# A change to a kernel

A Trainium2 kernel in Tile. Each change is traced through the code before it is run; then its result is given, and at the end why.

## The inputs

From the reference program:

~~~python
D_MODEL = 1024
BATCH = 1
SEQ = 512
DEPTH = 1
HEAD_DIM = 64
N_HEADS_A = 8
N_HEADS_B = 8
N_HEADS = N_HEADS_A + N_HEADS_B
D_A = N_HEADS_A * HEAD_DIM
D_B = N_HEADS_B * HEAD_DIM
D_MIX = D_A + D_B
N_IDX_HEADS = 4
IDX_DIM = 64
TOPK_MAX = 256
DIL_PATTERNS = ((128, 1), (512, 4), (2048, 16))
BLOCK = 128
N_BUCKETS = 32
MAX_DISTANCE = 128
EPS = 1e-6
SPLITS = (D_A, D_A, D_A, D_A, N_IDX_HEADS * IDX_DIM, IDX_DIM, N_IDX_HEADS, D_B, D_B, D_B, D_B)
D_IN = sum(SPLITS)
SSD_EXPAND = 2
SSD_D_INNER = SSD_EXPAND * D_MODEL
SSD_HEAD_DIM = 64
SSD_HEADS = SSD_D_INNER // SSD_HEAD_DIM
SSD_GROUPS = 4
SSD_HEADS_PER_GROUP = SSD_HEADS // SSD_GROUPS
SSD_STATE = 128
SSD_CONV = 4
SSD_CHUNK = 128
SSD_CONV_CH = SSD_D_INNER + 2 * SSD_GROUPS * SSD_STATE
SSD_DT_MIN = 0.001
SSD_DT_MAX = 0.1
DA_HEAD_DIM = 64
DA_HEADS = D_MODEL // (2 * DA_HEAD_DIM)
DA_V_DIM = 2 * DA_HEAD_DIM
DA_WIDTH = DA_HEADS * 2 * DA_HEAD_DIM
Q_BLOCK = 128
N_BRANCH = 2
D_FF = 2816
def setup_inputs(seed=0):
    out = dict(first_inputs(seed))
    for name, value in second_inputs(seed + 1).items():
        if name != "x":
            out[name + "_2"] = value
    return out
def setup_inputs(seed=0):
    import zlib
    import numpy as np
    out = dict(_drawn_inputs(seed))
    spreads = {}
    factors = {'norm_gain': 4.105,
     'rel_bias': 4.439,
     'q_norm_a': 8.0,
     'k_norm_a': 8.0,
     'q_norm_b': 8.0,
     'k_norm_b': 8.0,
     'gate_b_2': 64.0,
     'ssd_conv_b_2': 32.168,
     'ssd_D_2': 23.624,
     'da_lambda_q1_2': 64.0,
     'da_lambda_k1_2': 25.416,
     'da_lambda_q2_2': 168.808,
     'ffn2_post_g_2': 27.281,
     'ffn1_pre_g_2': 8.0,
     'ffn1_post_g_2': 8.0,
     'mix_pre_g_2': 7.894,
     'ssd_dt_bias_2': 6.747,
     'ssd_A_log_2': 8.0,
     'ssd_norm_g_2': 8.0,
     'da_subln_g_2': 8.0,
     'mix_post_g_2': 8.0,
     'ffn2_pre_g_2': 5.05}
    for name, (base, spread) in spreads.items():
        noise = np.random.default_rng([zlib.crc32(name.encode()), seed]).standard_normal(out[name].shape)
        drawn = base * np.exp(spread * noise) if base else spread * noise
        out[name] = __import__('jax').numpy.asarray(drawn.astype(out[name].dtype))
    for name, factor in factors.items():
        out[name] = (out[name] * factor).astype(out[name].dtype)
    return out
~~~

## The kernel

This version passes the check below. Parts that the changes do not touch are left out, as marked.

~~~python
import math
from contextlib import ExitStack
import numpy as np
import concourse.bass as bass
import concourse.tile as tile
from concourse import mybir
from concourse.masks import make_identity
F32 = mybir.dt.float32
F32R = mybir.dt.float32r
I32 = mybir.dt.int32
AF = mybir.ActivationFunctionType
ALU = mybir.AluOpType
PSUM = bass.MemoryType.PSUM
DRAM = bass.MemoryType.DRAM
P = 128
S = 512
NT = S // P
D = 1024
KD = D // P
EPS = 1e-6
BIG = 1e30
N_BUCKETS = 32
TOPK = 128
DIL_PATTERNS = ((128, 1), (512, 4), (2048, 16))
NREV = 640
HALVES = (slice(0, S // 2), slice(S // 2, S))
DT_ORDER = (7, 3, 2, 5, 4, 0, 1, 6)
def f(ap):
    return ap.bitcast(F32)
def merge(*streams):
    live = [[0, n, g] for g, n in streams if g is not None]
    while live:
        x = min(live, key=lambda x: x[0] / max(x[1], 1))
        try:
            next(x[2])
            x[0] += 1
        except StopIteration:
            live.remove(x)
def seq(*streams):
    def run():
        for g, _ in streams:
            yield from g
    return run(), sum(n for _, n in streams)
def take(gen, n):
    def run():
        for _ in range(n):
            next(gen, None)
            yield
    return run(), n
class Net:
    def __init__(self, ctx, tc, a):
        self.tc, self.nc, self.a = tc, tc.nc, a
        pool = lambda name, bufs, **k: ctx.enter_context(tc.tile_pool(name=name, bufs=bufs, **k))
# ... lines 54 to 63 left out
        self.idn = self.con.tile([P, P], F32, name="idn")
        make_identity(nc, self.idn)
        self.ones = self.con.tile([P, P], F32, name="ones")
        nc.vector.memset(self.ones, 1.0)
    def defer(self, n, fn):
        self.later.append([n, fn])
    def tick(self):
        for x in self.later:
            x[0] -= 1
        while self.later and self.later[0][0] <= 0:
            self.later.pop(0)[1]()
    def flush(self):
        while self.later:
            self.later.pop(0)[1]()
    def nm(self, s):
        self.n += 1
        return f"{s}_{self.n}"
    def U(self, name, dt=F32):
        return self.up.tile([P, S], dt, name=self.nm(name), tag="u")
    def st(self, name, n, dt=F32):
        assert n <= 32
        t = self.small.tile([P, 32], dt, name=self.nm(name), tag="st", bufs=40)
        return t[:, :n]
    BANKS = {"mm": 3, "s": 2, "t": 2, "o": 1}
    def bank(self, tag):
        return self.ps.tile([P, S], F32, name=self.nm("ps_" + tag), tag=tag, bufs=self.BANKS[tag])
    def dense_banks(self, n):
        out = []
        for _ in range(n):
            out.append(self.bank(self.dense[self.nd % len(self.dense)]))
            self.nd += 1
        return out
    def rsqrt(self, v, n, name):
        nc = self.nc
        y, t = self.st(name + "y", n), self.st(name + "t", n)
        yi = y.bitcast(I32)
        nc.vector.tensor_scalar(yi, v.bitcast(I32), 1, None, op0=ALU.logical_shift_right)
        nc.vector.tensor_scalar(yi, yi, -1, 0x5F3759DF, op0=ALU.mult, op1=ALU.add)
        for _ in range(3):
            nc.vector.scalar_tensor_tensor(t, y, -0.5, y, op0=ALU.mult, op1=ALU.mult)
            nc.vector.tensor_tensor(t, t, v, op=ALU.mult)
            nc.vector.scalar_tensor_tensor(y, t, 1.5, y, op0=ALU.add, op1=ALU.mult)
        return y
    def bcast_cols(self, col, b):
        for c in range(col.shape[1]):
            self.nc.tensor.matmul(b[:, c * P:(c + 1) * P], col[:, c:c + 1].to_broadcast([P, P]), self.idn,
                                  start=True, stop=True)
    def rstd_feat(self, sq, name):
        nc = self.nc
        n = sq.shape[1] // P
        p = self.bank("t")
        for c in range(n):
            nc.tensor.matmul(p[:, c:c + 1], sq[:, c * P:(c + 1) * P], self.ones[:, 0:1], start=True, stop=True)
        v = self.st(name + "v", n)
        nc.vector.tensor_scalar(v, p[:, :n], 1.0 / D, EPS, op0=ALU.mult, op1=ALU.add)
        return self.rsqrt(v, n, name)
    def split(self, src, name, scale=None, out=None):
        nc = self.nc
        hi, lo = out or (self.U(name + "h", F32R), self.U(name + "l", F32R))
        if scale is None:
            nc.scalar.copy(hi, src)
            nc.vector.tensor_tensor(lo, src, f(hi), op=ALU.subtract)
        else:
            nc.scalar.activation(hi, src, AF.Copy, scale=scale)
            nc.vector.scalar_tensor_tensor(lo, src, scale, f(hi), op0=ALU.mult, op1=ALU.subtract)
        return hi, lo
    def wload(self, W, k0, nk, c0, w):
        nc = self.nc
        view = lambda t: t.rearrange("p (k m) -> p k m", m=P if w <= P else 256)[:, :nk, :w]
        raw = view(self.wp.tile([P, 1024], F32, name=self.nm("wr"), tag="wr", bufs=5))
        hi = view(self.wp.tile([P, 1024], F32R, name=self.nm("wh"), tag="wh", bufs=4))
        lo = view(self.wp.tile([P, 1024], F32R, name=self.nm("wl"), tag="wl", bufs=4))
        src = W[k0 * P:(k0 + nk) * P, c0:c0 + w]
        nc.sync.dma_start(raw, src.rearrange("(k p) m -> p k m", p=P))
        nc.scalar.copy(hi, raw)
        nc.vector.tensor_tensor(lo, raw, f(hi), op=ALU.subtract)
        return [(hi[:, k], lo[:, k]) for k in range(nk)]
    def mm3(self, p, ah, al, bh, bl, first, last):
        nc = self.nc
        nc.tensor.matmul(p, ah, bh, start=first, stop=False)
        nc.tensor.matmul(p, ah, bl, start=False, stop=False)
        nc.tensor.matmul(p, al, bh, start=False, stop=last)
    def feat_group(self, jobs, xs, k0=0, order=None, halves=False):
        nk = len(xs)
        step = 8 if max(job[2] for job in jobs) <= P else 4
        cols = [(i, j, min(P, w - j)) for i, (_, _, w, _, _) in enumerate(jobs) for j in range(0, w, P)]
        order = order or tuple(range(nk))
        pieces = {}
        def sweep(cs):
            n = cs.stop - cs.start
            banks = self.dense_banks(len(cols))
            for x, kk in enumerate(order):
                c = kk // step
                if c not in pieces:
                    kc = c * step
                    pieces[c] = [self.wload(W, k0 + kc, min(step, nk - kc), c0, w) for W, c0, w, _, _ in jobs]
                for (i, j, m), b in zip(cols, banks):
                    wh, wl = pieces[c][i][kk % step]
                    self.mm3(b[:m, :n], wh[:, j:j + m], wl[:, j:j + m], *(z[:, cs] for z in xs[kk]),
                             kk == order[0], kk == order[-1])
                if x % 2:
                    self.tick()
                    yield
            for (i, j, m), b in zip(cols, banks):
                jobs[i][3](jobs[i][4] + j // P, b[:m, :n], cs)
            self.tick()
            yield
        if halves:
            return [(sweep(cs), nk // 2 + 1) for cs in HALVES]
        return sweep(slice(0, S)), nk // 2 + 1
    def feat(self, W, xs, c0, ncols, evac, k0=0, wide=1, order=None, first=0):
        groups = [self.feat_group([(W, c0 + cg + c, min(256, ncols - cg - c), evac, first + (cg + c) // P)
                                   for c in range(0, min(256 * wide, ncols - cg), 256)], xs, k0, order)
                  for cg in range(0, ncols, 256 * wide)]
        return seq(*groups)
    def tok(self, W, xs, c0, ncols, evac):
        nk = len(xs)
        def run():
            for cg in range(0, ncols, 256):
                ws = self.wload(W, 0, 4, c0 + cg, 256) + self.wload(W, 4, 4, c0 + cg, 256)
                for t in range(NT):
                    b = self.dense_banks(1)[0][:, :256]
                    for k in range(nk):
                        xh, xl = (z[:, t * P:(t + 1) * P] for z in xs[k])
                        self.mm3(b, xh, xl, *ws[k], k == 0, k == nk - 1)
                    evac(cg // 256, t, b)
                    self.tick()
                    yield
        return run(), ncols // 256 * NT
    def load_vectors(self):
# ... lines 194 to 196 left out
        for name in ("norm_gain", "ffn1_pre_g_2", "ffn1_post_g_2", "mix_pre_g_2", "gate_b_2", "ssd_conv_b_2",
                     "ssd_norm_g_2", "da_subln_g_2", "mix_post_g_2", "ffn2_pre_g_2", "ffn2_post_g_2"):
            k = a[name].shape[1] // P
            rows.append((a[name][0].rearrange("(k p) -> k p", p=P), n, k))
            self.cols[name] = (0, n, k)
            n += k
        conv = [(a["ssd_conv_w_2"][0, j].rearrange("(k p) -> k p", p=P), 24 * j, 24) for j in range(4)]
        self.vecs = []
        for i, rs in enumerate((rows, conv)):
            m = rs[-1][1] + rs[-1][2]
            raw = self.con.tile([P, P], F32, name=f"vraw{i}")
# ... lines 208 to 211 left out
            v = self.con.tile([P, m], F32, name=f"vec{i}")
            nc.vector.tensor_copy(v, t)
            self.vecs.append(v)
    def gvec(self, name):
        i, o, k = self.cols[name]
        return self.vecs[i][:, o:o + k]
    def silu_feat(self, psum, rb, name):
        nc = self.nc
        z, th = self.U(name + "z"), self.U(name + "t")
        nc.vector.scalar_tensor_tensor(z, psum, 0.5, rb, op0=ALU.mult, op1=ALU.mult)
        nc.scalar.activation(th, z, AF.Tanh)
        nc.vector.scalar_tensor_tensor(z, th, 1.0, z, op0=ALU.add, op1=ALU.mult)
        return z
    def probs(self, q, k, qb, toe, L, nmax, den):
        nc = self.nc
        nk = (qb + 1) * P
        s = self.bank("s")[:, :nk]
        nc.tensor.matmul(s, q[:, qb * P:(qb + 1) * P], k[:, :nk], start=True, stop=True)
        nc.vector.tensor_tensor_reduce(out=L, in0=s, in1=toe, scale=-1.0, scalar=3.0e38, op0=ALU.add, op1=ALU.min,
                                       accum_out=nmax)
        nc.scalar.activation(L, L, AF.Exp, bias=nmax, scale=-1.0, accum_out=den)
    def softmax_part(self, s, bias, L, nmax, den):
        nc = self.nc
        nc.vector.tensor_tensor_reduce(out=L, in0=s, in1=bias, scale=-1.0, scalar=3.0e38, op0=ALU.add, op1=ALU.min,
                                       accum_out=nmax)
        nc.scalar.activation(L, L, AF.Exp, bias=nmax, scale=-1.0, accum_out=den)
    def to_pt(self, L, qb, alt):
        nc = self.nc
        pt = self.U("pt")
        b = self.bank("t")
        for kb in range(qb + 1):
            nc.tensor.transpose(b[:, kb * P:(kb + 1) * P], L[:, kb * P:(kb + 1) * P], self.idn)
        nk = (qb + 1) * P
        (nc.scalar.copy if alt else nc.vector.tensor_copy)(pt[:, :nk], b[:, :nk])
        return pt
    def qk_norm_proj(self, xs, rcol, c0, name, gain=None):
# ... lines 248 to 250 left out
        def evac(cg, t, b):
# ... lines 252 to 258 left out
            sq = self.U(name + "sq")[:, :256]
            nc.gpsimd.tensor_tensor(sq, raw, raw, op=ALU.mult)
            nc.vector.tensor_reduce(raws["ssq"][:, t * 4:(t + 1) * 4], sq.rearrange("p (h d) -> p h d", d=64),
                                    axis=mybir.AxisListType.X, op=ALU.add)
# ... lines 263 to 267 left out
            for tt in range(NT):
                w = raws[tt].rearrange("p (h d) -> p h d", d=64)
                nc.gpsimd.tensor_tensor(w, w, r[:, tt * 4:(tt + 1) * 4].unsqueeze(2).to_broadcast([P, 4, 64]),
                                        op=ALU.mult)
            for j in range(2):
# ... lines 273 to 275 left out
                if gain is None:
                    nc.vector.tensor_copy(out[cg * 2 + j], tb)
                else:
                    nc.scalar.activation(out[cg * 2 + j], tb, AF.Copy, scale=gain)
        return out, self.tok(self.a["w_in"][0], xs, c0, 512, evac)
    def v_proj(self, W, xs, rcol, c0, ncols, name):
        nc = self.nc
        out = [[self.U(name) for _ in range(ncols // S)] for _ in range(NT)]
        def evac(cg, t, b):
            o = out[t][cg // 2][:, (cg % 2) * 256:(cg % 2 + 1) * 256]
            nc.scalar.activation(o, b, AF.Copy, scale=rcol[:, t:t + 1])
        return out, self.tok(W, xs, c0, ncols, evac)
    def load_x(self):
        nc, a = self.nc, self.a
        self.res = [self.U(f"res{i}") for i in range(KD)]
        ssq = self.st("xssq", 2 * NT)
        for c in range(NT):
            xt = [self.U(f"xt{h}") for h in range(2)]
            for h in range(2):
                (nc.sync if h else nc.scalar).dma_start(xt[h], a["x"][0, c * P:(c + 1) * P, h * S:(h + 1) * S])
            for g in range(2):
                p = self.bank("mm")
                for j in range(4):
                    nc.tensor.transpose(p[:, j * P:(j + 1) * P], xt[g][:, j * P:(j + 1) * P], self.idn)
                for j in range(4):
                    o, i = self.res[g * 4 + j][:, c * P:(c + 1) * P], p[:, j * P:(j + 1) * P]
                    (nc.vector.tensor_copy if j % 2 else nc.scalar.copy)(o, i)
                sq = self.U("xsq")
                nc.scalar.activation(sq, xt[g], AF.Square, accum_out=ssq[:, 2 * c + g:2 * c + g + 1])
# ... lines 305 to 309 left out
    def toeplitz(self):
        nc, a = self.nc, self.a
        rb = self.con.tile([N_BUCKETS, 16], F32, name="relb")
        nc.sync.dma_start(rb, a["rel_bias"])
        tv = self.dram.tile([16, NREV], F32, name="tv")
# ... lines 315 to 324 left out
        for g in (2, 3, 0, 1):
            t = self.dram.tile([4, P, NREV], F32, name=f"tvs{g}")
            src = bass.AP(tensor=tv.tensor, offset=tv.offset + g * 4 * NREV, ap=[[NREV, 4], [0, P], [1, NREV]])
            nc.sync.dma_start(t, src)
            self.tvs.append((g, t))
        self.tvs = dict(self.tvs)
    def toe(self, h, nk):
        t = self.up.tile([P, S], F32, name=self.nm("toe"), tag="toe", bufs=3)[:, :nk]
        tv = self.tvs[h // 4]
        src = bass.AP(tensor=tv.tensor, offset=tv.offset + (h % 4) * P * NREV + P - 1 + S - nk,
                      ap=[[NREV - 1, P], [1, nk]])
        self.nc.sync.dma_start(t, src)
        return t
    def index_scores(self, qi, ki, wt, scores):
        nc = self.nc
        def run():
            for qb in range(1, NT):
                nk = (qb + 1) * P
                sc = self.U(f"score{qb}")[:, :nk]
                for h in range(4):
# ... lines 345 to 349 left out
                    if h == 0:
                        nc.vector.tensor_scalar(sc, s, 0.0, w, op0=ALU.max, op1=ALU.mult)
                    else:
                        r = self.U("relu")[:, :nk]
                        nc.scalar.activation(r, s, AF.Relu)
                        nc.vector.scalar_tensor_tensor(sc, r, w, sc, op0=ALU.mult, op1=ALU.add)
                    yield
                nc.gpsimd.affine_select(out=sc[:, nk - P:], in_=sc[:, nk - P:], pattern=[[-1, P]], base=0,
                                        channel_multiplier=1, compare_op=ALU.is_ge, fill=-3.0e38)
                scores.append(sc)
        return run(), 12
    def topk(self, scores, masks):
        nc = self.nc
        def run():
            for qb in range(1, NT):
# ... lines 365 to 367 left out
                for it in range(TOPK // 8):
                    m8 = self.small.tile([P, 8], F32, name=self.nm("m8"), tag="m8", bufs=2)
# ... lines 370 to 375 left out
                nc.vector.tensor_scalar(mk, mk, 1.0, BIG, op0=ALU.subtract, op1=ALU.mult)
                masks.append(mk)
        return run(), 3 * TOPK // 8
    def attend(self, qT, kT, v, h0, masks, name, out):
# ... lines 380 to 382 left out
        def scores(u):
            qb, h = units[u]
            nk = (qb + 1) * P
            if h == 0:
                den[qb] = self.st(name + "den", 8), self.st(name + "nmx", 8)
            bm = self.toe(h0 + h, nk)
            if masks[qb] is not None:
                nc.gpsimd.tensor_tensor(bm, masks[qb], bm, op=ALU.add)
            L[u] = self.U(name + "p")[:, :nk]
            off = 64 * (h % 2)
            self.probs(qT[h // 2][off:off + 64], kT[h // 2][off:off + 64], qb, bm, L[u],
                       den[qb][1][:, h:h + 1], den[qb][0][:, h:h + 1])
        def transposes(u):
            pts[u] = self.to_pt(L.pop(u), units[u][0], u % 2)
        def values(u):
# ... lines 398 to 404 left out
            if h == 7:
                rden = self.st(name + "rd", 8)
                nc.vector.reciprocal(rden, den[qb][0])
                ot = self.U(name + "ot")
                nc.vector.tensor_tensor(ot.rearrange("p (h d) -> p h d", d=64), o[qb].rearrange("p (h d) -> p h d", d=64),
                                        rden.unsqueeze(2).to_broadcast([P, 8, 64]), op=ALU.mult)
                tb = self.bank("t")
                for j in range(4):
                    nc.tensor.transpose(tb[:, j * P:(j + 1) * P], ot[:, j * P:(j + 1) * P], self.idn)
                r = self.U(name + "oT")
                nc.scalar.copy(r, tb)
                out.append(r)
        def run():
            n = len(units)
            for i in range(n + 3):
                if i < n:
                    scores(i)
                if 0 <= i - 2 < n:
                    transposes(i - 2)
                if 0 <= i - 3 < n:
                    values(i - 3)
                yield
        return run(), len(units) + 3
    def gate_mix(self, oT, sz, name):
        out = []
        for j in range(4):
            m = self.U(name)
            for qb in range(NT):
                qs = slice(qb * P, (qb + 1) * P)
                self.nc.vector.tensor_tensor(m[:, qs], oT[qb][:, j * P:(j + 1) * P], sz[j][:, qs], op=ALU.mult)
            out.append(self.split(m, name))
        return out
    def keep_res(self):
        self.kept = self.dram.tile([D, S], F32, name=self.nm("kept"))
        for i in range(KD):
            self.nc.sync.dma_start(self.kept[i * P:(i + 1) * P], self.res[i])
        self.res = None
    def load_res(self):
        self.res = [self.U("res") for i in range(KD)]
        for i in range(KD):
            self.nc.sync.dma_start(self.res[i], self.kept[i * P:(i + 1) * P])
    def block1(self, after):
        nc, a = self.nc, self.a
        W = a["w_in"][0]
        rcol = self.load_x()
        self.load_vectors()
        ng = self.gvec("norm_gain")
        xs = [self.split(self.res[i], f"x{i}", ng[:, i:i + 1]) for i in range(KD)]
        self.keep_res()
        gq = {}
        for s in "ab":
            g = self.con.tile([P, 2], F32, name="gqk" + s)
            for j, n in enumerate(("q_norm_", "k_norm_")):
                for h in range(2):
                    nc.sync.dma_start(g[h * 64:(h + 1) * 64, j:j + 1], a[n + s][0].unsqueeze(1))
            o = self.con.tile([P, 1], F32, name="gq" + s)
            nc.vector.tensor_scalar(o, g[:, 0:1], g[:, 1:2], 0.125, op0=ALU.mult, op1=ALU.mult)
            gq[s] = o
        rb = self.U("rb")
        tb = self.bank("t")
        self.bcast_cols(rcol, tb)
        nc.scalar.copy(rb, tb)
        qi = [self.U("qi") for _ in range(2)]
        ki, wi = self.U("ki"), self.U("wi")
        def evac_ki(m, b, cs):
            nc.vector.tensor_tensor(ki[0:64], b[0:64], rb[0:64], op=ALU.mult)
            nc.vector.tensor_copy(ki[64:128], ki[0:64])
            nc.scalar.copy(wi[64:68], b[64:68])
        self.dense = ["mm", "mm", "mm", "s"]
        merge(self.feat_group([(W, 2048, 256, lambda m, b, cs: nc.scalar.copy(qi[m], b), 0),
                               (W, 2304, 68, evac_ki, 0)], xs))
        self.dense = ["mm"]
        self.toeplitz()
        tb = self.bank("t")
        for c in range(NT):
            nc.tensor.transpose(tb[:, c * 4:(c + 1) * 4], wi[64:68, c * P:(c + 1) * P], self.idn[64:68, 64:68])
        wt = self.con.tile([P, 16], F32, name="wt")
        nc.vector.tensor_copy(wt, tb[:, :16])
        masks, scores = [None], [None]
        kT, dk = self.qk_norm_proj(xs, rcol, 2884, "kb")
        qT, dq = self.qk_norm_proj(xs, rcol, 2372, "qb", gq["b"])
        v, dv = self.v_proj(W, xs, rcol, 3396, 512, "vb")
        merge(seq(dk, dq, dv), self.index_scores(qi, ki, wt, scores))
        ob, zb, oa, za = [], [None] * 4, [], [None] * 4
        kA, dk = self.qk_norm_proj(xs, rcol, 512, "ka")
        qA, dq = self.qk_norm_proj(xs, rcol, 0, "qa", gq["a"])
        vA, dv = self.v_proj(W, xs, rcol, 1024, 512, "va")
        merge(self.attend(qT, kT, v, 8, [None] * NT, "b", ob), seq(dk, dq, dv), self.topk(scores, masks))
        def z_proj(c0, out, name):
            return self.feat(W, xs, c0, 512, lambda m, b, cs: out.__setitem__(m, self.silu_feat(b, rb, name)))
        def add_res(m, b, cs):
            nc.vector.tensor_tensor(self.res[m][:, cs], self.res[m][:, cs], b, op=ALU.add)
        def w_out(oT, z, name, k0):
            def run():
                if k0:
                    self.load_res()
                ms = self.gate_mix(oT, z, name)
                yield from self.feat(a["w_out"][0], ms, 0, D, add_res, k0=k0)[0]
            return run(), 12
        merge(self.attend(qA, kA, vA, 0, masks, "a", oa),
              seq(z_proj(3908, zb, "zb"), z_proj(1536, za, "za"), w_out(ob, zb, "mb", 4)))
        ms = self.gate_mix(oa, za, "ma")
        merge(self.feat(a["w_out"][0], ms, 0, D - 256, add_res))
        self.leave(a["w_out"][0], ms, D - 256, add_res, after)
    def begin(self, g, name):
        self.pre = (self.gvec(g), name, [], self.U(name + "acc"))
        self.xs = self.pre[2]
        self.rcol, self.rb = self.st(name + "rc", NT), self.U(name + "rb")
    def chain(self, half, post=None):
        nc = self.nc
        cs = HALVES[half]
        gc, name, xs, acc = self.pre or (None, "", None, None)
        def parts():
            if post:
                ys, yacc, yname = post
                r = self.rstd_feat(yacc[:, cs], yname)
                pb = self.bank("t")[:, :S // 2]
                self.bcast_cols(r, pb)
                yield
            for m in range(KD):
                if post:
                    nc.vector.tensor_tensor(ys[m][:, cs], ys[m][:, cs], pb, op=ALU.mult)
                    (nc.gpsimd if m else nc.vector).tensor_tensor(self.res[m][:, cs], self.res[m][:, cs],
                                                                  ys[m][:, cs], op=ALU.add)
                if self.pre:
                    if half == 0:
                        xs.append((self.U(name + "xh", F32R), self.U(name + "xl", F32R)))
                    self.split(self.res[m][:, cs], name, gc[:, m:m + 1], [z[:, cs] for z in xs[m]])
                if m % 2:
                    yield
            if not self.pre:
                self.store(half)
        def rstd():
            for m in range(KD):
                if m == 0:
                    nc.scalar.activation(acc[:, cs], self.res[0][:, cs], AF.Square)
                else:
                    t = self.U(name + "sq")[:, cs]
                    nc.scalar.activation(t, self.res[m][:, cs], AF.Square)
                    nc.gpsimd.tensor_tensor(acc[:, cs], acc[:, cs], t, op=ALU.add)
            yield
            r = self.rstd_feat(acc[:, cs], name)
            nc.vector.tensor_copy(self.rcol[:, 2 * half:2 * half + 2], r)
            b = self.bank("t")[:, :S // 2]
            self.bcast_cols(r, b)
            nc.scalar.copy(self.rb[:, cs], b)
            if half:
                self.keep_res()
            yield
        return (parts(), 5 if post else 4), (rstd(), 2)
    def enter(self, W, c0, evac):
        first, second = self.pending
        A, B = self.feat_group([(W, c0, 256, evac, 0)], self.xs, halves=True)
        merge(take(A[0], 4), seq(second[0], first[1]))
        merge(seq(A, take(B[0], 4)), second[1])
        merge(B)
    def leave(self, W, xs, c0, evac, after, post=None):
        A, B = self.feat_group([(W, c0, D - c0, evac, c0 // P)], xs, halves=True)
        merge(A)
        if after:
            self.begin(*after)
        else:
            self.pre = None
        chains = [self.chain(half, post) for half in range(2)]
        merge(B, chains[0][0])
        self.pending = chains
    def postnorm(self, W, hs, g, coef, name, tail, after):
        nc = self.nc
        gc = self.gvec(g)
        self.load_res()
        acc = self.U(name + "acc")
        ys = []
        def evac(m, b, cs):
            if m == len(ys):
                ys.append(self.U(name + "y"))
            nc.vector.tensor_scalar(ys[m][:, cs], b, gc[:, m:m + 1], coef, op0=ALU.mult, op1=ALU.mult)
            if m == 0:
                nc.scalar.activation(acc[:, cs], b, AF.Square)
            else:
                t = self.U(name + "sq")[:, cs]
                nc.scalar.activation(t, b, AF.Square)
                nc.vector.tensor_tensor(acc[:, cs], acc[:, cs], t, op=ALU.add)
        merge(self.feat(W, hs, 0, D - tail, evac))
        self.leave(W, hs, D - tail, evac, after, (ys, acc, name))
    def ffn(self, pre, after):
        nc, a = self.nc, self.a
        xs, rb = self.xs, self.rb
        Wg, Wu = a[pre + "_w_gate_2"][0], a[pre + "_w_up_2"][0]
        hs = []
        gate = {}
        self.dense = ["mm", "mm", "mm", "s", "s", "o"]
        def evac_gate(m, b, cs):
            if cs.start == 0:
                gate[m] = self.U(pre + "g")
            t = gate[m][:, cs]
            nc.vector.tensor_tensor(t, b, rb[:, cs], op=ALU.mult)
            nc.scalar.activation(t, t, AF.Silu)
        def evac_up(m, b, cs):
            u = self.U(pre + "u")
            nc.vector.tensor_tensor(u, b, rb, op=ALU.mult)
            nc.gpsimd.tensor_tensor(u, u, gate.pop(m), op=ALU.mult)
            hs.append(self.split(u, pre + "h"))
        self.enter(Wg, 0, evac_gate)
        groups = [self.feat_group([(Wu, 0, 256, evac_up, 0)], xs)]
        for c in range(256, Wg.shape[1], 256):
            groups.append(self.feat_group([(Wg, c, 256, evac_gate, c // P), (Wu, c, 256, evac_up, c // P)], xs))
        merge(seq(*groups))
        self.postnorm(a[pre + "_w_down_2"][0], hs, pre + "_post_g_2", 0.5, pre, P, after)
    def lam(self, lam_init):
        nc, a = self.nc, self.a
        t = self.con.tile([P, 4, 64], F32, name="lamv")
        for i, n in enumerate(("q1", "k1", "q2", "k2")):
            v = a[f"da_lambda_{n}_2"]
            nc.sync.dma_start(t[:, i], bass.AP(tensor=v.tensor, offset=v.offset, ap=[[0, P], [1, 64]]))
        e = self.con.tile([P, 2], F32, name="lame")
        for i in range(2):
            nc.vector.tensor_tensor_reduce(out=t[:, 2 * i], in0=t[:, 2 * i], in1=t[:, 2 * i + 1], scale=1.0, scalar=0.0,
                                           op0=ALU.mult, op1=ALU.add, accum_out=e[:, i:i + 1])
        nc.scalar.activation(e, e, AF.Exp)
        lam = self.con.tile([P, 1], F32, name="lam")
        nc.vector.tensor_tensor(lam, e[:, 0:1], e[:, 1:2], op=ALU.subtract)
        nc.vector.tensor_scalar(lam, lam, lam_init, None, op0=ALU.add)
        return lam
    def stack_q(self, x, name):
        nc = self.nc
        q0, q1 = self.U(name + "s", F32R), self.U(name + "s", F32R)
        nc.scalar.copy(q0[0:64], x[0:64])
        nc.scalar.copy(q1[64:128], x[64:128])
        nc.vector.tensor_tensor(q0[64:128], x[0:64], f(q0[0:64]), op=ALU.subtract)
        nc.vector.tensor_tensor(q1[0:64], x[64:128], f(q1[64:128]), op=ALU.subtract)
        return q0, q1
    def stack_k(self, x, name):
        nc = self.nc
        k0, k1, lo = (self.U(name + "s", F32R) for _ in range(3))
        nc.scalar.copy(k0[0:64], x[0:64])
        nc.scalar.copy(k1[64:128], x[64:128])
        nc.scalar.copy(k0[64:128], x[0:64])
        nc.scalar.copy(k1[0:64], x[64:128])
        nc.gpsimd.tensor_tensor(lo[0:64], x[0:64], f(k0[0:64]), op=ALU.subtract)
        nc.gpsimd.tensor_tensor(lo[64:128], x[64:128], f(k1[64:128]), op=ALU.subtract)
        return k0, k1, lo
    def qk(self, s, q, k, i, qs, nk):
        hs = slice(64 * i, 64 * i + 64)
        self.nc.tensor.matmul(s, q[i][:, qs], k[i][:, :nk], start=True, stop=False)
        self.nc.tensor.matmul(s, q[i][hs, qs], k[2][hs, :nk], start=False, stop=True)
    def diff_attention(self, q, k, v, lam, lam_init, da):
        nc = self.nc
        dist = self.U("dist")
        nc.gpsimd.iota(dist, pattern=[[-1, S]], base=S - P, channel_multiplier=1, allow_small_or_imprecise_dtypes=True)
        nc.gpsimd.affine_select(out=dist, in_=dist, pattern=[[-1, S]], base=S - P, channel_multiplier=1,
                                compare_op=ALU.is_ge, fill=1.0e33)
        sub = self.con.tile([P, 1], F32, name="subg")
        nc.vector.tensor_scalar(sub, self.gvec("da_subln_g_2"), 1.0 - lam_init, None, op0=ALU.mult)
        units = [(h, qb) for h in range(8) for qb in range(NT)]
        A, pts, o, oc, ssq, toes = {}, {}, {}, {}, {}, {}
        lags = {}
        def scores(u):
            h, qb = units[u]
            nk = (qb + 1) * P
            if qb == 0:
                toes[h] = self.U("toe")
                nc.gpsimd.tensor_scalar(toes[h], dist, -(2.0 ** -(h + 1)), None, op0=ALU.mult)
            L = [self.U("dp")[:, :nk] for _ in range(2)]
            nmax, den = self.st("dmx", 2), self.st("dden", 2)
            for i in range(2):
                s = self.bank("s")[:, :nk]
                self.qk(s, q[h], k[h], i, slice(qb * P, (qb + 1) * P), nk)
                self.softmax_part(s, toes[h][:, S - nk:], L[i], nmax[:, i:i + 1], den[:, i:i + 1])
            A[u] = L, den
        def weights(u):
            (L0, L1), den = A[u]
            nc.vector.reciprocal(den, den)
            nc.vector.tensor_tensor(den[:, 1:2], den[:, 1:2], lam, op=ALU.mult)
            nc.gpsimd.tensor_tensor(L1, L1, den[:, 1:2].to_broadcast(L1.shape), op=ALU.mult)
        def combine(u):
            (L0, L1), den = A[u]
            nc.vector.scalar_tensor_tensor(L0, L0, den[:, 0:1], L1, op0=ALU.mult, op1=ALU.subtract)
# ... lines 682 to 696 left out
        def squares(h):
            oc[h] = self.U("doc")
            nc.vector.tensor_scalar(oc[h], o.pop(h), -(2.0 ** 71), 2.0 ** 71, op0=ALU.max, op1=ALU.min)
            if h % 2 == 0:
                ssq[h] = self.st("dssq", 2 * NT)
            sq = self.U("dsq")
            for i in range(NT):
                n = h % 2 * NT + i
                nc.scalar.activation(sq[:, i * P:(i + 1) * P], oc[h][:, i * P:(i + 1) * P], AF.Square,
                                     scale=2.0 ** -40, accum_out=ssq[h - h % 2][:, n:n + 1])
        def norm(h):
            n = 2 * NT
            w, ok = self.st("dv", n), self.st("dok", n)
            s = ssq.pop(h)
            nc.vector.tensor_scalar(w, s, 1.0 / P, EPS * 2.0 ** -80, op0=ALU.mult, op1=ALU.add)
            nc.vector.tensor_scalar(ok, s, 2.0 ** 48, 2.0 ** -40, op0=ALU.is_lt, op1=ALU.mult)
            r = self.rsqrt(w, n, "d")
            nc.vector.tensor_tensor(r, r, ok, op=ALU.mult)
            for i in range(2):
                x = oc[h + i].rearrange("p (q e) -> p q e", e=P)
                nc.gpsimd.tensor_tensor(x, x, r[:, i * NT:(i + 1) * NT].unsqueeze(2).to_broadcast([P, NT, P]),
                                        op=ALU.mult)
        def finish(h):
            tb = self.bank("t")
            x = oc.pop(h)
            for qb in range(NT):
                nc.tensor.transpose(tb[:, qb * P:(qb + 1) * P], x[:, qb * P:(qb + 1) * P], self.idn)
            da.append(self.split(tb, "da", sub))
        n = len(units)
        def run():
# ... lines 727 to 741 left out
    def conv_silu(self, m, psum, rb, out):
        nc = self.nc
        x, y, th = self.U("cx"), self.U("cy"), self.U("cth")
        nc.vector.tensor_tensor(x, psum, rb, op=ALU.mult)
        tap = lambda j: self.cw[:, 24 * j + m:24 * j + m + 1]
        nc.scalar.activation(y, x, AF.Identity, scale=tap(3), bias=self.cb[:, m:m + 1])
        for j in range(1, 4):
            nc.vector.scalar_tensor_tensor(y[:, j:], x[:, :S - j], tap(3 - j), y[:, j:], op0=ALU.mult, op1=ALU.add)
        nc.scalar.activation(th, y, AF.Tanh)
        nc.vector.scalar_tensor_tensor(out, th, 1.0, y, op0=ALU.add, op1=ALU.mult)
    def row_bc(self, name, n):
        v = self.a[name]
        t = self.con.tile([P, n], F32, name=name + "_bc")
        self.nc.sync.dma_start(t, bass.AP(tensor=v.tensor, offset=v.offset, ap=[[0, P], [1, n]]))
        return t
    def ssd_decays(self, W, xs, rb):
        nc, a = self.nc, self.a
        con = lambda n: self.con.tile([P, P], F32, name=n)
        bias = self.con.tile([32, 1], F32, name="dtb")
        nc.sync.dma_start(bias, a["ssd_dt_bias_2"].rearrange("a h -> h a"))
        raw = self.U("dtraw")
        def evac(m, b, cs):
            nc.vector.tensor_tensor(raw[:32], b, rb[:32], op=ALU.mult)
            nc.vector.tensor_scalar(raw[:32], raw[:32], bias, None, op0=ALU.add)
        yield from self.feat(W, xs, 5120, 32, evac, order=DT_ORDER)[0]
# ... lines 767 to 804 left out
        self.acd = self.dram.tile([P, P], F32, name="acd")
# ... lines 806 to 810 left out
        last, self.cmask = self.U("last")[:, :P], con("cmask")
        nc.gpsimd.memset(last, 1.0)
        nc.gpsimd.affine_select(out=last, in_=last, pattern=[[0, P]], base=-(P - 1), channel_multiplier=1,
                                compare_op=ALU.is_ge, fill=0.0)
        nc.gpsimd.memset(self.cmask, 0.0)
        nc.gpsimd.affine_select(out=self.cmask, in_=self.cmask, pattern=[[1, P]], base=0, channel_multiplier=-1,
                                compare_op=ALU.is_ge, fill=-BIG)
        b = self.bank("s")[:, :P]
# ... lines 819 to 824 left out
        nc.vector.tensor_tensor(self.ddt, self.ddt, self.dt, op=ALU.mult)
    def ssd_inputs(self, g, W, xs, rcolh, rb, pre):
        nc = self.nc
        pre["xt"] = [None] * 4
        def turned(x, put):
            def fn():
                tb = self.bank("t")
                for c in range(NT):
                    nc.tensor.transpose(tb[:, c * P:(c + 1) * P], x[:, c * P:(c + 1) * P], self.idn)
                t = self.U("xt")
                nc.scalar.copy(t, tb)
                put(t)
            self.defer(2, fn)
        def evac_x(m, b, cs):
            xT = self.U("xT")
            self.conv_silu(g * 4 + m, b, rb, xT)
            turned(xT, lambda t: pre["xt"].__setitem__(m, t))
        def evac_b(m, b, cs):
            pre["BT"] = self.U("BT")
            self.conv_silu(16 + g, b, rb, pre["BT"])
            turned(pre["BT"], lambda t: pre.__setitem__("Bt", t))
        def evac_c(m, b, cs):
            pre["CT"] = self.U("CT")
            self.conv_silu(20 + g, b, rb, pre["CT"])
        pre["sz"] = [None] * NT
        def evac_z(cg, t, b):
            if cg == 0:
                pre["sz"][t] = self.U("sz")
            o = pre["sz"][t][:, cg * 256:(cg + 1) * 256]
            th = self.U("zth")[:, :256]
            nc.scalar.activation(o, b, AF.Copy, scale=rcolh[:, t:t + 1])
            nc.scalar.activation(th, b, AF.Tanh, scale=rcolh[:, t:t + 1])
            nc.vector.scalar_tensor_tensor(o, th, 1.0, o, op0=ALU.add, op1=ALU.mult)
        return (self.feat_group([(W, 4096 + g * P, P, evac_b, 0), (W, 4608 + g * P, P, evac_c, 0)], xs),
                self.feat(W, xs, 2048 + g * S, S, evac_x), self.tok(W, xs, g * S, S, evac_z))
    def ssd_group(self, g, pre, out):
# ... lines 861 to 865 left out
        st = {"prev": None}
        ys, Ms, xts = [], {}, pre["xt"]
        ssq = self.st("yssq", NT)
        BT, CT, Bt, sz = pre["BT"], pre["CT"], pre["Bt"], pre["sz"]
        def decays(c, i):
            E = self.U("E").rearrange("p (h l) -> p h l", l=P)
            src = bass.AP(tensor=self.acd.tensor, offset=self.acd.offset + (c * 32 + h0 + 4 * i) * P,
                          ap=[[0, P], [P, 4], [1, P]])
            nc.sync.dma_start(E, src)
            nc.gpsimd.tensor_tensor(E, E, self.cmask.unsqueeze(1).to_broadcast([P, 4, P]), op=ALU.add)
            for e in range(4):
                nc.scalar.activation(E[:, e], E[:, e], AF.Exp, bias=heads(self.nac, c, 1, 4 * i + e))
            for e in range(4):
                nc.vector.scalar_tensor_tensor(E[:, e], E[:, e], heads(self.dt, c, 1, 4 * i + e),
                                               st["cb"][:, c * P:(c + 1) * P], op0=ALU.mult, op1=ALU.mult)
            Ms[c, i] = E
        def chunk(c):
            cs = slice(c * P, (c + 1) * P)
            if c < NT - 1:
                Xd = self.U("Xd")
                for m in range(4):
                    nc.gpsimd.tensor_tensor(v3(Xd[:, m * P:(m + 1) * P]), v3(xts[m][:, cs]),
                                            bc(heads(self.ddt, c, 2, 2 * m), 2), op=ALU.mult)
            XD = self.U("XD")
            for m in range(4):
                nc.gpsimd.tensor_tensor(v3(XD[:, m * P:(m + 1) * P]), v3(xts[m][:, cs]),
                                        bc(self.dsk[:, h0 + 2 * m:h0 + 2 * m + 2], 2), op=ALU.mult)
            yd = self.bank("s")
# ... lines 894 to 896 left out
            y = self.U("y")
            ys.append(y)
            nc.vector.tensor_tensor(y, yd, XD, op=ALU.add)
            yield
            if c > 0:
# ... lines 902 to 904 left out
                nc.vector.tensor_tensor(v3(t), v3(yo), bc(heads(self.eac, c)), op=ALU.mult)
                nc.gpsimd.tensor_tensor(y, y, t, op=ALU.add)
                yield
            if c < NT - 1:
# ... lines 909 to 911 left out
                if st["prev"] is None:
                    nc.scalar.copy(new, so)
                else:
                    t = self.U("pd")
                    nc.gpsimd.tensor_tensor(v3(t), v3(st["prev"]), bc(heads(self.cdec, c)), op=ALU.mult)
                    nc.vector.tensor_tensor(new, so, t, op=ALU.add)
                st["prev"] = new
                yield
        def gated(c):
            nc.gpsimd.tensor_tensor(ys[c], ys[c], sz[c], op=ALU.mult)
            nc.scalar.activation(self.U("ysq"), ys[c], AF.Square, accum_out=ssq[:, c:c + 1])
        def run():
# ... lines 924 to 939 left out
        def tail():
# ... lines 941 to 947 left out
            yield
            ng = self.gvec("ssd_norm_g_2")
            for m in range(4):
                tb = self.bank("t")
                for c in range(NT):
                    nc.tensor.transpose(tb[:, c * P:(c + 1) * P], ys[c][:, m * P:(m + 1) * P], self.idn)
                out.append(self.split(tb, "yk", ng[:, g * 4 + m:g * 4 + m + 1]))
                yield
        return (run(), 12), (tail(), 6)
    def mixer(self, after):
        nc, a = self.nc, self.a
        W = a["w_in_2"][0]
        lam_init = 0.8 - 0.6 * math.exp(0.0)
        xs, rb, rcol = self.xs, self.rb, self.rcol
        q, k, v, da = {}, {}, [[None] * 2 for _ in range(NT)], []
        half_k = {}
        def evac_k(m, b, cs):
            if cs.start == 0:
                half_k[m] = self.U("kT")
            nc.vector.tensor_tensor(half_k[m][:, cs], b, rb[:, cs], op=ALU.mult)
            if cs.stop == S:
                x = half_k.pop(m)
                self.defer(1, lambda: k.__setitem__(m, self.stack_k(x, "k")))
        def evac_q(m, b, cs):
            x = self.U("qT")
            nc.vector.scalar_tensor_tensor(x, b, 0.125, rb, op0=ALU.mult, op1=ALU.mult)
            self.defer(1, lambda: q.__setitem__(m, self.stack_q(x, "q")))
        def v_pair(j):
            def evac(cg, t, b):
                if j % 2 == 0:
                    v[t][j // 2] = self.U("v")
                o = v[t][j // 2][:, j % 2 * 256:(j % 2 + 1) * 256]
                nc.scalar.activation(o, b, AF.Copy, scale=rcol[:, t:t + 1])
            return self.tok(W, xs, 7200 + 256 * j, 256, evac)
        def q_pair(j):
            return self.feat(W, xs, 5152 + 256 * j, 256, evac_q, first=2 * j)
        def qkv_pair(j):
            return seq(self.feat(W, xs, 6176 + 256 * j, 256, evac_k, first=2 * j), q_pair(j), v_pair(j))
        self.enter(W, 6176, evac_k)
        rcolh = self.con.tile([P, NT], F32, name="rcolh")
        nc.vector.tensor_scalar(rcolh, rcol, 0.5, None, op0=ALU.mult)
        gbh = self.con.tile([P, 16], F32, name="gbh")
        nc.vector.tensor_scalar(gbh, self.gvec("gate_b_2"), 0.5, None, op0=ALU.mult)
        self.cw = self.con.tile([P, 96], F32, name="cwh")
        nc.vector.tensor_scalar(self.cw, self.vecs[1], 0.5, None, op0=ALU.mult)
        self.cb = self.con.tile([P, 24], F32, name="cbh")
        nc.vector.tensor_scalar(self.cb, self.gvec("ssd_conv_b_2"), 0.5, None, op0=ALU.mult)
        self.dsk = self.row_bc("ssd_D_2", 32)
        lam = self.lam(lam_init)
        merge(seq(q_pair(0), v_pair(0)))
        self.flush()
        self.dense = ["mm"]
        def gates(i, m0, n, th):
            def evac(m, b, cs):
                t = self.U("gate")
                nc.vector.tensor_tensor(t, b, rb, op=ALU.mult)
                nc.scalar.activation(t, t, AF.Tanh, scale=0.5, bias=gbh[:, i * 8 + m:i * 8 + m + 1])
                th.append(t)
            return self.feat(W, xs, 8224 + i * D + m0 * P, n * P, evac, first=m0)
        th0, th1 = [], []
        pres = [{} for _ in range(4)]
        ins = [self.ssd_inputs(g, W, xs, rcolh, rb, pres[g]) for g in range(4)]
        attention, n = self.diff_attention(q, k, v, lam, lam_init, da)
        fill = [[qkv_pair(1), (self.ssd_decays(W, xs, rb), 5), ins[0][0]], [qkv_pair(2), ins[0][1]],
                [qkv_pair(3), gates(1, 0, 4, th1)], [gates(1, 4, 4, th1)]]
        for j in range(4):
            merge(take(attention, 8), seq(*fill[j]))
            self.flush()
        merge((attention, n - 32), ins[0][2])
        def evac_att(m, b, cs):
            nc.vector.scalar_tensor_tensor(th1[m], th1[m], 1.0, b, op0=ALU.add, op1=ALU.mult)
        ysd, ms = [None] * KD, []
        yks = [[] for _ in range(4)]
        def branch(g):
            def evac(m, b, cs):
                if g == 0:
                    ysd[m] = self.U("ysd")
                    nc.scalar.copy(ysd[m], b)
                    return
                nc.vector.tensor_tensor(ysd[m], ysd[m], b, op=ALU.add)
                if g == 3:
                    nc.vector.scalar_tensor_tensor(ysd[m], th0[m], 1.0, ysd[m], op0=ALU.add, op1=ALU.mult)
                    nc.gpsimd.tensor_tensor(ysd[m], ysd[m], th1[m], op=ALU.add)
                    ms.append(self.split(ysd[m], "mg", 0.5))
            return self.feat(a["ssd_w_branch_2"][0], yks[g], 0, D, evac, k0=g * 4)
        att = self.feat(a["da_w_branch_2"][0], da, 0, D, evac_att)
        groups = [self.ssd_group(0, pres[0], yks[0])]
        merge(groups[0][0], seq(att, *ins[1][:2]))
        self.flush()
        for g in range(1, 4):
            groups.append(self.ssd_group(g, pres[g], yks[g]))
            merge(groups[g - 1][1], take(groups[g][0][0], 2), ins[g][2])
            merge((groups[g][0][0], 10), seq(branch(g - 1), *(ins[g + 1][:2] if g < 3 else [gates(0, 0, 4, th0)])))
            self.flush()
        merge(groups[3][1], gates(0, 4, 4, th0))
        merge(branch(3))
        self.dense = ["mm", "mm", "mm", "s", "s", "o"]
        self.postnorm(a["w_out_2"][0], ms, "mix_post_g_2", 1.0, "mo", 256, after)
    def store(self, half):
        nc = self.nc
        for c in range(2 * half, 2 * half + 2):
            for g in range(2):
                b = self.bank("mm")
                for j in range(4):
                    nc.tensor.transpose(b[:, j * P:(j + 1) * P], self.res[g * 4 + j][:, c * P:(c + 1) * P], self.idn)
                o = self.U("out")
                (nc.scalar.copy if g else nc.vector.tensor_copy)(o, b)
                nc.sync.dma_start(self.out[0, c * P:(c + 1) * P, g * S:(g + 1) * S], o)
def _bucket(dist):
    d = np.maximum(dist, 0)
    df = np.maximum(d, 1).astype(np.float32)
    me = N_BUCKETS // 2
    large = me + (np.log(df / np.float32(me)) / np.float32(math.log(128 / me))
                  * np.float32(N_BUCKETS - me)).astype(np.int32)
    return np.where(d < me, d, np.minimum(large, N_BUCKETS - 1))
def constants():
    dist = S - 1 - np.arange(NREV)
    onehot = (np.arange(N_BUCKETS)[:, None] == _bucket(dist)[None]).astype(np.float32)
    mult = sum(((dist >= 0) & (dist % d == 0) & (dist <= w)).astype(np.float32) for w, d in DIL_PATTERNS)
    addc = np.empty((16, NREV), np.float32)
    addc[:8] = np.where(dist >= 0, 0.0, -BIG)
    addc[8:] = np.where(mult > 0, np.log(np.maximum(mult, 1)), -BIG)
    return {"c_onehot": onehot, "c_addc": addc}
BLOCKS = (("ffn1_pre_g_2", "ffn1"), ("mix_pre_g_2", "mix"), ("ffn2_pre_g_2", "ffn2"))
def body(tc, a, out, stages=4):
    with ExitStack() as ctx:
        net = Net(ctx, tc, a)
        net.out = out
        after = lambda i: BLOCKS[i - 1] if stages > i else None
        net.block1(after(1))
        if stages > 1:
            net.ffn("ffn1", after(2))
        if stages > 2:
            net.mixer(after(3))
        if stages > 3:
            net.ffn("ffn2", None)
        merge(net.pending[1][0])
_INS = ["x", "norm_gain", "w_in", "w_out", "rel_bias", "q_norm_a", "k_norm_a", "q_norm_b", "k_norm_b", "ffn1_pre_g_2",
        "ffn1_w_gate_2", "ffn1_w_up_2", "ffn1_w_down_2", "ffn1_post_g_2", "mix_pre_g_2", "w_in_2", "gate_b_2",
        "ssd_conv_w_2", "ssd_conv_b_2", "ssd_dt_bias_2", "ssd_A_log_2", "ssd_D_2", "ssd_norm_g_2", "ssd_w_branch_2",
        "da_lambda_q1_2", "da_lambda_k1_2", "da_lambda_q2_2", "da_lambda_k2_2", "da_subln_g_2", "da_w_branch_2",
        "w_out_2", "mix_post_g_2", "ffn2_pre_g_2", "ffn2_w_gate_2", "ffn2_w_up_2", "ffn2_w_down_2", "ffn2_post_g_2"]
_OUTS = [((1, S, D), "float32")]
def kernel(**inputs):
    import concourse.bacc as _bacc
    import concourse.tile as _tile
    from concourse.bass_utils import run_bass_kernel_spmd as _run
    nc = _bacc.Bacc("TRN2", target_bir_lowering=False, num_devices=1)
    arrays, args = {}, {}
    ins = {n: np.ascontiguousarray(inputs[n]) for n in _INS}
    ins.update(constants())
    for name, x in ins.items():
        arrays[f"in_{name}_dram"] = x
        args[name] = nc.dram_tensor(f"in_{name}_dram", x.shape, mybir.dt.from_np(x.dtype), kind="ExternalInput").ap()
    out = nc.dram_tensor("out_0_dram", _OUTS[0][0], F32, kind="ExternalOutput").ap()
    with _tile.TileContext(nc) as tc:
        body(tc, args, out)
    r = _run(nc, [arrays], core_ids=[0])
    return r.results[0]["out_0_dram"]
~~~

## The check

Each version is built for the chip and then run in the instruction-level simulator with its race detector on. The run must end, and the outputs must be finite and agree with the reference within bounds. A version can fail by a data race, a semaphore race, a deadlock, NaN or inf, wrong values, a read of memory that it has not written, or a refusal by the build. The simulator fills memory that was never written with NaN and refuses most reads of bytes that still belong to an earlier tile. Tile gives a tile its slot at its first write; tiles of one tag take their slots in the order in which the code first writes them, while other ready work may be reordered; a deadlock over slots is found when the kernel is built. The race detector takes semaphore waits and drains, with what follows from them, as order. Queue order serves between TensorE's matmuls and transposes, except in the row-tile case below; on another engine it does not order a compute instruction's write after an earlier compute instruction's read, whatever the distance. It also counts as data races, when nothing orders them, two engines on one PSUM bank and 32-partition quadrant, reads included; two matmuls from different row tiles of one tiling mode into one bank and quadrant; and two Pool instructions in which different Q7 cores both read or both write the same 16 partitions, the cores being counted from each operand's start partition. A wait on an engine's compute instruction covers its earlier compute instructions. Most reads of SBUF or PSUM bytes last written under another tensor's name are refused, padding included.

## Change 1, to the kernel above

~~~diff
--- before.py
+++ after.py
@@ -507,7 +507,7 @@
         merge(self.feat(a["w_out"][0], ms, 0, D - 256, add_res))
         self.leave(a["w_out"][0], ms, D - 256, add_res, after)
     def begin(self, g, name):
-        self.pre = (self.gvec(g), name, [], self.U(name + "acc"))
+        self.pre = (self.gvec(g), name, [None] * KD, self.U(name + "acc"))
         self.xs = self.pre[2]
         self.rcol, self.rb = self.st(name + "rc", NT), self.U(name + "rb")
     def chain(self, half, post=None):
@@ -524,11 +524,11 @@
             for m in range(KD):
                 if post:
                     nc.vector.tensor_tensor(ys[m][:, cs], ys[m][:, cs], pb, op=ALU.mult)
-                    (nc.gpsimd if m else nc.vector).tensor_tensor(self.res[m][:, cs], self.res[m][:, cs],
+                    (nc.gpsimd if m % 2 else nc.vector).tensor_tensor(self.res[m][:, cs], self.res[m][:, cs],
                                                                   ys[m][:, cs], op=ALU.add)
                 if self.pre:
                     if half == 0:
-                        xs.append((self.U(name + "xh", F32R), self.U(name + "xl", F32R)))
+                        xs[m] = self.U(name + "xh", F32R), self.U(name + "xl", F32R)
                     self.split(self.res[m][:, cs], name, gc[:, m:m + 1], [z[:, cs] for z in xs[m]])
                 if m % 2:
                     yield
@@ -541,7 +541,7 @@
                 else:
                     t = self.U(name + "sq")[:, cs]
                     nc.scalar.activation(t, self.res[m][:, cs], AF.Square)
-                    nc.gpsimd.tensor_tensor(acc[:, cs], acc[:, cs], t, op=ALU.add)
+                    (nc.vector if half else nc.gpsimd).tensor_tensor(acc[:, cs], acc[:, cs], t, op=ALU.add)
             yield
             r = self.rstd_feat(acc[:, cs], name)
             nc.vector.tensor_copy(self.rcol[:, 2 * half:2 * half + 2], r)
@@ -553,10 +553,12 @@
             yield
         return (parts(), 5 if post else 4), (rstd(), 2)
     def enter(self, W, c0, evac):
-        first, second = self.pending
+        (parts0, rstd0), (parts1, rstd1) = self.pending
         A, B = self.feat_group([(W, c0, 256, evac, 0)], self.xs, halves=True)
-        merge(take(A[0], 4), seq(second[0], first[1]))
-        merge(seq(A, take(B[0], 4)), second[1])
+        merge(take(A[0], 1))
+        merge(take(parts1[0], 1))
+        merge(take(A[0], 3), parts0, seq(parts1, rstd0))
+        merge(seq(A, take(B[0], 4)), rstd1)
         merge(B)
     def leave(self, W, xs, c0, evac, after, post=None):
         A, B = self.feat_group([(W, c0, D - c0, evac, c0 // P)], xs, halves=True)
@@ -565,9 +567,9 @@
             self.begin(*after)
         else:
             self.pre = None
-        chains = [self.chain(half, post) for half in range(2)]
-        merge(B, chains[0][0])
-        self.pending = chains
+        self.pending = [self.chain(half, post) for half in range(2)]
+        merge(take(B[0], B[1] - 1), take(self.pending[0][0][0], 3))
+        merge(B)
     def postnorm(self, W, hs, g, coef, name, tail, after):
         nc = self.nc
         gc = self.gvec(g)
@@ -1081,7 +1083,8 @@
             net.mixer(after(3))
         if stages > 3:
             net.ffn("ffn2", None)
-        merge(net.pending[1][0])
+        for parts, _ in net.pending:
+            merge(parts)
 _INS = ["x", "norm_gain", "w_in", "w_out", "rel_bias", "q_norm_a", "k_norm_a", "q_norm_b", "k_norm_b", "ffn1_pre_g_2",
         "ffn1_w_gate_2", "ffn1_w_up_2", "ffn1_w_down_2", "ffn1_post_g_2", "mix_pre_g_2", "w_in_2", "gate_b_2",
         "ssd_conv_w_2", "ssd_conv_b_2", "ssd_dt_bias_2", "ssd_A_log_2", "ssd_D_2", "ssd_norm_g_2", "ssd_w_branch_2",
~~~

### Trace

1. The diff, hunk by hunk.
 - `begin`: the `xs` list becomes `[None] * KD`, eight placeholders.
 - `chain`/`parts`: the residual add alternates VectorE/Pool by `m % 2`; `xs[m] = ...` replaces `append` (tag "u").
 - `rstd`: the half 1 accumulation into `acc` moves to VectorE.
 - `enter`: one step of A, one step of parts1, then three streams: A's next three steps, the rest of parts0, and parts1 followed by rstd0. Tags "t", "mm"/"s"/"o", "u" and "st" are touched.
 - `leave`: B without its last step is merged with three steps of parts0; then B's evacuation.
 - `body`: both pending `parts` are drained instead of only the second.

2. Tuple shapes. `chain` returns `(parts(), n), (rstd(), 2)`. `self.pending[0][0][0]` is therefore the parts0 generator. In `enter`, `parts0`, `rstd0`, `parts1` and `rstd1` are (generator, count) pairs, as `merge` and `seq` need, and `take(parts1[0], 1)` receives a bare generator. In `body`, `merge(parts)` receives a pair. All are consistent.

3. `nk = len(xs)` in `feat_group` is evaluated when `enter` calls it. With `append`, a half-filled list would give 4 or 6; the placeholders give 8. `self.xs = self.pre[2]` is the same list object, so later assignments are seen by the sweeps. `xs[kk]` is read lazily inside `sweep`.

4. Does `leave` run the right steps of B? FFN: 22 operands, B[1] = 12. A sweep yields 11 times on odd x, then evacuates and yields. `take(B[0], 11)` emits all matmuls and no evacuation; `merge(B)` then evacuates. Mixer: nk = 8, count 5, take 4. Block1: nk = 4, count 3, take 2. In each case the evacuation of half 1 precedes `enter` or the drain in `body`.

5. What does parts0 read in `leave`? `merge(A)` has emitted every half 0 evacuation, including the final columns, so `ys[m][:, 0:256]`, `yacc[:, 0:256]` and, in block1, `self.res[m][:, 0:256]` are complete. B's later evacuation touches columns 256 to 511. With `post`, three steps are: rstd plus broadcast, m = 0,1, m = 2,3. Without it they are m = 0..5.

6. Can A in `enter` meet a `None`? With `post`: `take(A[0], 1)` uses kk = 0,1, already set. One step of parts1 emits its `rstd_feat` and broadcast over half 1; `yacc` half 1 was finished by `merge(B)`. The merge counts are 3, 5 and 7 (5+2). Picking the lowest ratio, ties to the first stream:
 - A kk 2,3 (set in `leave`), ratio 1/3.
 - parts0 m 4,5, ratio 1/5.
 - parts1 m 0,1, then m 2,3, ratio 2/7.
 - parts0 m 6,7, ratio 2/5.
 - parts1 m 4,5, ratio 3/7.
 - A kk 4,5, ratio 2/3.
 - parts0 ends.
 - parts1 m 6,7, then rstd0 squares, ratio 5/7.
 - A kk 6,7.
 - rstd0's second part.
 Every `xs[m]` is assigned before A or parts1 takes it.

7. The same without `post` (block1 into ffn1). `leave` covered m = 0..5, the single parts1 step covers m = 0,1. Counts are 3, 4, 6: A kk 2,3; parts0 m 6,7; parts1 m 2,3 and 4,5; parts0 ends; A kk 4,5; the rest follows. No `None` here either.

8. The evacuation of A reads `rb[:, 0:256]`, written at the end of rstd0. A has used 1 + 3 = 4 of its five steps when the three-way merge ends, and that merge exhausts rstd0. The evacuation is the first A step in the next merge. B's four steps read half 1 of `xs`, complete by then; B's own evacuation is in `merge(B)`, after rstd1 wrote `rb[:, 256:512]`.

9. Do two live `pb` tiles fit tag "t" with two banks? parts0 writes p0 and pb0 in `leave`. pb0 stays live to m = 7 in `enter`. parts1 now writes p1 and pb1 before that. p1 can take p0's slot, since p0's last read is the `tensor_scalar` into `v`. pb1 is written from `r`, computed after p1's last read, so p1's slot is free. Slots come from a free pool at first write rather than by fixed rotation, and long-lived tiles in tag "u" beside short ones require that too. Both banks are then pb0 and pb1.

10. Who next wants a "t" bank? rstd0's `rstd_feat`. By step 6 parts0's last read of pb0, and parts1's of pb1, are emitted before it. No evacuation in either `enter` takes a "t" bank: `evac_gate` takes none and `evac_k` only defers `stack_k`. No slot waits on an instruction behind its own tag order. In `body`, parts0 finishes before parts1 asks for p1, and `store` uses "mm".

11. Dense banks: A takes two in `enter` after B of `leave` has been evacuated, and B of `enter` opens only after A's evacuation through `seq`. The early start of A adds no second open sweep. Weight pieces: 256 columns give `step` 4, two pieces, as before, inside four "wh"/"wl" slots.

12. Tag "u": `leave` now holds 8 `xs` tiles (12 in block1) beside the still-live operands of B, where it formerly made 16. The others are made in `enter`, after B's operands are dead. The peak falls. Pool sizes lie in the unprinted part of `__init__`; nothing here raises demand.

13. Engines. The residual add and the `acc` add have fp32 SBUF operands, starting at partition 0, legal on VectorE and Pool. Pool never gets `pb`; the multiply reading PSUM remains on VectorE with one PSUM input. The Trainium skill's PSUM page bars Pool from PSUM and allows VectorE one tensor input there. The cross-engine read after write on `self.res[m]` and `acc` is through named tiles, whose semaphores Tile emits.

14. Late binding: `parts` tests `self.pre` when run. `begin` or the `None` assignment happens in the same `leave` that makes the chains, and no other `leave` comes before they end. Within the chains, `keep_res` sets `self.res = None` only in rstd1, after both parts and rstd0. `ys`, `yacc` and `yname` are closed over. Final block: `self.pre` is `None`, parts0 performs m 4..7 and `store(0)`, then parts1 runs everything and `store(1)`; all output rows are written.

15. Weighing: the arithmetic is unchanged and only emission order and engine choice move. The riskiest new access is pb1's write while pb0 is live in two "t" banks; the `tensor_scalar` into `v`, p1's last read, frees the bank it needs. The next risk, A reading `xs[4..7]`, closes by the merge order in step 6. The forecast is a pass, with residual doubt only over slot behaviour in the builder.

Verdict before the run: it passes the check (chance of passing: 90 in 100).

### Result

The version passed the check.

## Why change 1 passed

A near version read memory that it had not written, or went out of bounds:

~~~text
RuntimeError: Attempt to read data for sbuf tensor ffn1rb_900_4189 (id: 655) accessed memory that's potentially conflicting with
  - pt_851_3933 (line 82, 
~~~

From that version to this one:

~~~diff
--- before.py
+++ after.py
@@ -508,5 +508,5 @@
         self.leave(a["w_out"][0], ms, D - 256, add_res, after)
     def begin(self, g, name):
-        self.pre = (self.gvec(g), name, [], self.U(name + "acc"))
+        self.pre = (self.gvec(g), name, [None] * KD, self.U(name + "acc"))
         self.xs = self.pre[2]
         self.rcol, self.rb = self.st(name + "rc", NT), self.U(name + "rb")
@@ -529,5 +529,5 @@
                 if self.pre:
                     if half == 0:
-                        xs.append((self.U(name + "xh", F32R), self.U(name + "xl", F32R)))
+                        xs[m] = self.U(name + "xh", F32R), self.U(name + "xl", F32R)
                     self.split(self.res[m][:, cs], name, gc[:, m:m + 1], [z[:, cs] for z in xs[m]])
                 if m % 2:
~~~

`enter` calls `feat_group` while the split operands are only partly made, and `nk = len(xs)` is read at that call. With `[None] * KD` it is 8, so A has four matmul steps and a fifth that evacuates. `take(A[0], 1)` and `take(A[0], 3)` use the four. The evacuation comes in the next merge, after `seq(parts1, rstd0)` has emitted `nc.scalar.copy(self.rb[:, cs], b)`. Each `xs[kk]` is looked up inside the sweep and is assigned before that.

The near version started from `[]` and used `append`. Entering ffn1, `leave` had run three steps of parts0, m = 0 to 5, so `nk` was 6. A then evacuated on its fourth step, inside the three-way merge. At that point the third stream had emitted parts1 to m = 7 and rstd0's squares, but not its copy into `rb`. `evac_gate` read `rb[:, cs]` first. The message names that tile, `ffn1rb`, over bytes of an earlier `pt` tile. The sweep would also have dropped kk = 6 and 7.

The deciding rules: `len` is taken at the call (code), and most reads of bytes still under another tensor's name are refused, this one of `ffn1rb` included (message).

On a chip. No chip run of this version is shown, and a pass in the simulator leaves that open.

The trace in hindsight. The forecast was right. Step 3 decided it: it saw that `append` would leave a list of 4 or 6 and that the placeholders give 8. It stopped short of the consequence, the early evacuation reading `rb`; step 8 supplies the count that prevents this, four of five steps used. The merge orders in steps 6 and 7 recount correctly. Step 15 ranked the two "t" banks as the main risk, and step 9 rested on slots being taken from a free pool; the pass settles that the build accepts it. Step 12 left the unprinted pool sizes open; the build settles the space.

To carry over. When a generator is built before its operand list is full, check every length taken at construction, then count its steps to confirm that the evacuation still follows the writer of each tile it reads.
